# Stick-breaking attention: logits as 64-row matmuls per head, causal mask added on the Vector engine, banks regrouped by head parity

A Trainium2 kernel in Tile, reviewed for correctness before it was run.

## The reference

~~~python
import math
import jax, jax.numpy as jnp
from jax import lax
import numpy as np
D_MODEL = 1024
BATCH = 1
SEQ = 256
DEPTH = 4
CHUNK = 64
N_MIXERS = 3
N_RET = (DEPTH + 2) // 3
N_CONV = (DEPTH + 1) // 3
N_SB = DEPTH // 3
RET_HEADS = 4
RET_DK = D_MODEL // RET_HEADS
RET_DV = 2 * D_MODEL // RET_HEADS
ROPE_BASE = 10000.0
CONV_WIDTH = 31
SB_HEADS = 16
SB_DH = D_MODEL // SB_HEADS
SB_BLOCK = 128
D_FF = 4 * D_MODEL
EPS = 1e-6
kernel_name = "hybrid_ret_conv_stickbreak_trunk"
def rms_norm(x, w):
    xf = x.astype(jnp.float32)
    y = xf * lax.rsqrt(jnp.mean(xf * xf, axis=-1, keepdims=True) + EPS)
    return (y * w.astype(jnp.float32)).astype(x.dtype)
def layer_norm(x, w, b):
    xf = x.astype(jnp.float32)
    mu = jnp.mean(xf, axis=-1, keepdims=True)
    var = jnp.mean(jnp.square(xf - mu), axis=-1, keepdims=True)
    y = (xf - mu) * lax.rsqrt(var + EPS)
    return y * w.astype(jnp.float32) + b.astype(jnp.float32)
def apply_rotary(t, seq_len):
    half = t.shape[-1] // 2
    inv_freq = ROPE_BASE ** (-jnp.arange(half, dtype=jnp.float32) / half)
    ang = jnp.arange(seq_len, dtype=jnp.float32)[:, None] * inv_freq[None, :]
    cos = jnp.cos(ang)[:, None, :]
    sin = jnp.sin(ang)[:, None, :]
    t1, t2 = t[..., :half], t[..., half:]
    return jnp.concatenate([t1 * cos - t2 * sin, t1 * sin + t2 * cos], axis=-1)
def retention_chunkwise(q, k, v):
    b, s, h, _ = q.shape
    n = s // CHUNK
    def to_chunks(t):
        return t.reshape(b, n, CHUNK, h, -1).transpose(1, 0, 3, 2, 4)
    log_g = jnp.log(1.0 - jnp.exp2(-5.0 - jnp.arange(h, dtype=jnp.float32)))
    idx = jnp.arange(CHUNK, dtype=jnp.float32)
    intra_decay = jnp.exp(log_g[:, None, None] * jnp.abs(idx[:, None] - idx[None, :]))
    q_decay = jnp.exp(log_g[:, None] * (idx + 1.0))[..., None]
    k_decay = jnp.exp(log_g[:, None] * (CHUNK - 1.0 - idx))[..., None]
    chunk_decay = jnp.exp(log_g * CHUNK)[:, None, None]
    def step(state, inp):
        qc, kc, vc = inp
        scores = jnp.einsum('bhcd,bhsd->bhcs', qc, kc) * intra_decay
        out = (jnp.einsum('bhcs,bhse->bhce', scores, vc)
               + jnp.einsum('bhcd,bhde->bhce', qc * q_decay, state))
        state = state * chunk_decay + jnp.einsum('bhsd,bhse->bhde', kc * k_decay, vc)
        return state, out
    state0 = jnp.zeros((b, h, q.shape[-1], v.shape[-1]), jnp.float32)
    _, out = lax.scan(step, state0, (to_chunks(q), to_chunks(k), to_chunks(v)))
    return out.transpose(1, 0, 3, 2, 4).reshape(b, s, h, -1)
def retention_mixer(xn, w_in, q_gain, k_gain, gn_w, gn_b, w_out):
    b, s, _ = xn.shape
    proj = xn @ w_in
    q, k, v, g = jnp.split(proj, [D_MODEL, 2 * D_MODEL, 4 * D_MODEL], axis=-1)
    q = rms_norm(q.reshape(b, s, RET_HEADS, RET_DK), q_gain).astype(jnp.float32)
    k = rms_norm(k.reshape(b, s, RET_HEADS, RET_DK), k_gain).astype(jnp.float32)
    v = v.reshape(b, s, RET_HEADS, RET_DV).astype(jnp.float32)
    q = apply_rotary(q, s)
    k = apply_rotary(k, s) * (RET_DK ** -0.5)
    y = retention_chunkwise(q, k, v)
    mu = jnp.mean(y, axis=-1, keepdims=True)
    var = jnp.mean(jnp.square(y - mu), axis=-1, keepdims=True)
    y = (y - mu) * lax.rsqrt(var + EPS)
    y = y * gn_w.astype(jnp.float32).reshape(RET_HEADS, RET_DV) + gn_b.astype(jnp.float32).reshape(RET_HEADS, RET_DV)
    y = y.reshape(b, s, 2 * D_MODEL).astype(xn.dtype)
    return (jax.nn.silu(g) * y) @ w_out
def conformer_conv_mixer(xn, pw1_w, pw1_b, dw_w, dw_b, ln_w, ln_b, pw2_w, pw2_b):
    h = xn @ pw1_w + pw1_b
    a, gate = jnp.split(h, 2, axis=-1)
    h = a * jax.nn.sigmoid(gate)
    h = lax.conv_general_dilated(
        h, dw_w[:, None, :].astype(h.dtype), window_strides=(1,),
        padding=[(CONV_WIDTH - 1, 0)],
        dimension_numbers=('NWC', 'WIO', 'NWC'),
        feature_group_count=D_MODEL) + dw_b
    h = layer_norm(h, ln_w, ln_b)
    h = jax.nn.silu(h).astype(xn.dtype)
    return h @ pw2_w + pw2_b
def stick_breaking_mixer(xn, w_in, q_gain, k_gain, w_out):
    b, s, _ = xn.shape
    proj = xn @ w_in
    q, k, v = jnp.split(proj, 3, axis=-1)
    q = rms_norm(q.reshape(b, s, SB_HEADS, SB_DH), q_gain).astype(jnp.float32).transpose(0, 2, 1, 3)
    k = rms_norm(k.reshape(b, s, SB_HEADS, SB_DH), k_gain).astype(jnp.float32).transpose(0, 2, 1, 3)
    v = v.reshape(b, s, SB_HEADS, SB_DH).astype(jnp.float32).transpose(0, 2, 1, 3)
    scale = SB_DH ** -0.5
    outs = []
    for b0 in range(0, s, SB_BLOCK):
        kend = b0 + SB_BLOCK
        z = jnp.einsum('bhqd,bhkd->bhqk', q[:, :, b0:kend], k[:, :, :kend]) * scale
        t_idx = b0 + jnp.arange(SB_BLOCK)
        s_idx = jnp.arange(kend)
        mask = s_idx[None, :] < t_idx[:, None]
        log_1mb = jnp.where(mask, jax.nn.log_sigmoid(-z), 0.0)
        log_w = jax.nn.log_sigmoid(z) + lax.cumsum(log_1mb, axis=3, reverse=True) - log_1mb
        a = jnp.where(mask, jnp.exp(log_w), 0.0)
        outs.append(jnp.einsum('bhqk,bhkd->bhqd', a, v[:, :, :kend]))
    y = jnp.concatenate(outs, axis=2).transpose(0, 2, 1, 3).reshape(b, s, D_MODEL).astype(xn.dtype)
    return y @ w_out
def squared_relu_mlp(xn, w1, w2):
    h = jax.nn.relu(xn @ w1)
    return (h * h) @ w2
def setup_inputs(seed: int = 0) -> dict:
    key = jax.random.key(seed)
    ks = iter(jax.random.split(key, 32))
    f32 = jnp.float32
    def nrm(shape, scale):
        return jax.random.normal(next(ks), shape, f32) * scale
    def gain(shape):
        return 1.0 + 0.02 * jax.random.normal(next(ks), shape, f32)
    D = D_MODEL
    return {
        "x": jax.random.normal(next(ks), (BATCH, SEQ, D), f32),
        "norm_mix": gain((DEPTH, D)),
        "norm_ffn": gain((DEPTH, D)),
        "ret_w_in": nrm((N_RET, D, 6 * D), D ** -0.5),
        "ret_q_norm": gain((N_RET, RET_DK)),
        "ret_k_norm": gain((N_RET, RET_DK)),
        "ret_gn_w": gain((N_RET, 2 * D)),
        "ret_gn_b": nrm((N_RET, 2 * D), 0.01),
        "ret_w_out": nrm((N_RET, 2 * D, D), (2 * D) ** -0.5),
        "conv_pw1_w": nrm((N_CONV, D, 2 * D), D ** -0.5),
        "conv_pw1_b": nrm((N_CONV, 2 * D), 0.01),
        "conv_dw_w": nrm((N_CONV, CONV_WIDTH, D), CONV_WIDTH ** -0.5),
        "conv_dw_b": nrm((N_CONV, D), 0.01),
        "conv_ln_w": gain((N_CONV, D)),
        "conv_ln_b": nrm((N_CONV, D), 0.01),
        "conv_pw2_w": nrm((N_CONV, D, D), D ** -0.5),
        "conv_pw2_b": nrm((N_CONV, D), 0.01),
        "sb_w_in": nrm((N_SB, D, 3 * D), D ** -0.5),
        "sb_q_norm": gain((N_SB, SB_DH)),
        "sb_k_norm": gain((N_SB, SB_DH)),
        "sb_w_out": nrm((N_SB, D, D), D ** -0.5),
        "ffn_w1": nrm((DEPTH, D, D_FF), D ** -0.5),
        "ffn_w2": nrm((DEPTH, D_FF, D), D_FF ** -0.5),
        "final_norm": gain((D,)),
    }
def reference(x, norm_mix, norm_ffn,
              ret_w_in, ret_q_norm, ret_k_norm, ret_gn_w, ret_gn_b, ret_w_out,
              conv_pw1_w, conv_pw1_b, conv_dw_w, conv_dw_b, conv_ln_w, conv_ln_b, conv_pw2_w, conv_pw2_b,
              sb_w_in, sb_q_norm, sb_k_norm, sb_w_out,
              ffn_w1, ffn_w2, final_norm):
    for i in range(DEPTH):
        kind = i % N_MIXERS
        j = i // N_MIXERS
        h = rms_norm(x, norm_mix[i])
        if kind == 0:
            m = retention_mixer(h, ret_w_in[j], ret_q_norm[j], ret_k_norm[j],
                                ret_gn_w[j], ret_gn_b[j], ret_w_out[j])
        elif kind == 1:
            m = conformer_conv_mixer(h, conv_pw1_w[j], conv_pw1_b[j], conv_dw_w[j], conv_dw_b[j],
                                     conv_ln_w[j], conv_ln_b[j], conv_pw2_w[j], conv_pw2_b[j])
        else:
            m = stick_breaking_mixer(h, sb_w_in[j], sb_q_norm[j], sb_k_norm[j], sb_w_out[j])
        x = x + m
        x = x + squared_relu_mlp(rms_norm(x, norm_ffn[i]), ffn_w1[i], ffn_w2[i])
    return rms_norm(x, final_norm)
_drawn_inputs = setup_inputs
def setup_inputs(seed=0):
    import zlib
    import numpy as np
    out = dict(_drawn_inputs(seed))
    spreads = {}
    factors = {'ret_q_norm': 3.941,
     'ret_k_norm': 3.81,
     'ret_gn_w': 3.886,
     'ret_gn_b': 7.832,
     'conv_pw1_b': 8.0,
     'conv_dw_b': 5.859,
     'conv_ln_w': 5.426,
     'conv_ln_b': 8.0,
     'conv_pw2_b': 7.444,
     'sb_q_norm': 28.374,
     'sb_k_norm': 27.884,
     'final_norm': 8.431}
    for name, (base, spread) in spreads.items():
        noise = np.random.default_rng([zlib.crc32(name.encode()), seed]).standard_normal(out[name].shape)
        drawn = base * np.exp(spread * noise) if base else spread * noise
        out[name] = __import__('jax').numpy.asarray(drawn.astype(out[name].dtype))
    for name, factor in factors.items():
        out[name] = (out[name] * factor).astype(out[name].dtype)
    return out
~~~

## The kernel before

This version passed the check below.

Parts that the change does not touch are left out, as marked.

~~~python
import numpy as np
from contextlib import ExitStack
import concourse.bass as bass
import concourse.tile as tile
from concourse import mybir
from concourse._compat import with_exitstack
F32 = mybir.dt.float32
F32R = mybir.dt.float32r
I32 = mybir.dt.int32
AF = mybir.ActivationFunctionType
ALU = mybir.AluOpType
AX = mybir.AxisListType
P = 128
D = 1024
S = 256
DFF = 4096
DEPTH = 4
NM = 3
RH = 4
DK = 256
DV = 512
CH = 64
CW = 31
SH = 16
DH = 64
EPS = 1e-6
DST = 6
SB_ORDER = (
    "p00 p01 r p02 p03 p10 n0 p11 p12 p13 t0 p20 n1 l0 s0 p21 w02 p22 p23 n2 w00 t1 p30 l1 p31 p32 s1"
    " w01 w12 p33 w10 t2 w11 v00 n3 l2 s2 v01 w22 v02 v03 t3 w20 v10 l3 v11 s3 w32 w21 v12 v13 w31 w30"
    " m0 m1",
    "m2 m3",
)
TP = dict(
# ... lines 35 to 40 left out
MANUAL = {mybir.EngineType.DVE, mybir.EngineType.PE, mybir.EngineType.Pool, mybir.EngineType.Activation}
NEG = -1e30
def _b_pair(name, l, c0, nkb):
    return [(name, l, "b", kb, c0) for kb in range(nkb)]
def _plan():
    u = []
    for i in range(DEPTH):
# ... lines 48 to 68 left out
        else:
            for b in range(4):
                u += [("sb_w_in", j, "qk", kb, b * 256) for kb in range(4)]
            for c in range(2):
                u += [("sb_w_in", j, "a", kb, 2 * D + c * 512) for kb in range(4)]
# ... lines 74 to 79 left out
            u += _b_pair("ffn_w2", i, p * 256, 8)
    return u
PLAN = _plan()
NUNIT = len(PLAN)
UPC = 2
NCHUNK = NUNIT // UPC
def _pack_weights(inp):
    out = np.empty((NCHUNK, P, UPC * 1024), np.float32)
    for n, (name, l, kind, kb, c0) in enumerate(PLAN):
        w = inp[name][l]
        nk, nc_ = (4, 256) if kind == "b" else (2, 512)
        blk = w[kb * nk * P : (kb + 1) * nk * P]
        if kind == "qk":
            blk = np.concatenate([blk[:, c0 : c0 + 256], blk[:, D + c0 : D + c0 + 256]], axis=1)
        else:
            blk = blk[:, c0 : c0 + nc_]
        o = out[n // UPC, :, (n % UPC) * 1024 : (n % UPC + 1) * 1024]
        o.reshape(P, nk, nc_)[...] = blk.reshape(nk, P, nc_).transpose(1, 0, 2)
    return out
def _param_cols():
    off, cols = 0, {}
    def add(key, n):
        nonlocal off
        cols[key] = off
        off += n
    add("norm_mix", DEPTH * 8)
    add("norm_ffn", DEPTH * 8)
    add("final", 8)
    for j in range(2):
        add(("rq", j), 2)
        add(("rk", j), 2)
        add(("gw", j), 16)
        add(("gb", j), 16)
    add("pw1b", 16)
    add("dww", 8 * CW)
    add("dwb", 8)
    add("lnw", 8)
    add("lnb", 8)
    add("pw2b", 8)
    add("sqe", 1)
    add("sqo", 1)
    add("sk", 1)
    return cols, off
PCOL, NPCOL = _param_cols()
NP0 = 2 * DEPTH * 8
def _pack_params(inp):
    out = np.zeros((P, NPCOL), np.float32)
    def put(key, vec):
        v = vec.reshape(-1, P).T
        out[:, PCOL[key] : PCOL[key] + v.shape[1]] = v
    put("norm_mix", inp["norm_mix"])
    put("norm_ffn", inp["norm_ffn"])
    put("final", inp["final_norm"])
    for j in range(2):
        put(("rq", j), inp["ret_q_norm"][j])
        put(("rk", j), inp["ret_k_norm"][j])
        put(("gw", j), inp["ret_gn_w"][j])
        put(("gb", j), inp["ret_gn_b"][j])
    put("pw1b", inp["conv_pw1_b"][0])
    dw = inp["conv_dw_w"][0]
    for t in range(8):
        out[:, PCOL["dww"] + t * CW : PCOL["dww"] + (t + 1) * CW] = dw[:, t * P : (t + 1) * P].T
    put("dwb", inp["conv_dw_b"][0])
    put("lnw", inp["conv_ln_w"][0])
    put("lnb", inp["conv_ln_b"][0])
    put("pw2b", inp["conv_pw2_b"][0])
    out[:DH, PCOL["sqe"]] = inp["sb_q_norm"][0]
    out[DH:, PCOL["sqo"]] = inp["sb_q_norm"][0]
    out[:DH, PCOL["sk"]] = inp["sb_k_norm"][0]
    out[DH:, PCOL["sk"]] = inp["sb_k_norm"][0]
    return out
def _const_cols():
    off, cols = 0, {}
    for key, n in [
        ("id", P), ("neg", P), ("U", P), ("m1", P), ("sc", 4), ("o32", 32), ("sel", 4),
        ("cos", S), ("sin", S), ("D", RH * 384),
    ]:
        cols[key] = off
        off += n
    return cols, off
CCOL, NCCOL = _const_cols()
def _consts():
    out = np.zeros((P, NCCOL), np.float32)
    def put(key, a):
        out[:, CCOL[key] : CCOL[key] + a.shape[1]] = a
    r = np.arange(P)
    put("id", np.eye(P))
    put("neg", np.where(r[:, None] >= r[None, :], NEG, 0.0))
    put("U", np.where(r[:, None] >= r[None, :], -1.0, 0.0))
    put("m1", np.full((P, P), -1.0))
    put("o32", np.full((P, 32), 1 / DK))
    put("sel", (r[:, None] // 32 == np.arange(4)[None, :]) / 32)
    put("sc", np.tile(np.array([[1 / 1024, 1 / 512, 1 / 256, 1 / 128]]), (P, 1)))
    half = DK // 2
    inv = np.float32(10000.0) ** (-np.arange(half, dtype=np.float32) / np.float32(half))
    ang = (np.arange(S, dtype=np.float32)[None, :] * inv[:, None].astype(np.float32)).astype(np.float32)
    put("cos", np.cos(ang.astype(np.float64)))
    put("sin", np.sin(ang.astype(np.float64)))
    t = np.arange(S)
    key, tok = t[:, None], t[None, :]
    same = key // CH == tok // CH
    for h in range(RH):
        lg = np.log(1.0 - 2.0 ** (-5.0 - h))
        m = np.where(same, np.exp(lg * np.abs(tok - key)), np.where(key < tok, np.exp(lg * (tok - key)), 0.0))
        out[:, CCOL["D"] + h * 384 : CCOL["D"] + h * 384 + 256] = m[:P]
        out[:, CCOL["D"] + h * 384 + 256 : CCOL["D"] + (h + 1) * 384] = m[P:, P:]
    return out
def v3(ap, a, b):
    return ap.rearrange("p (a b) -> p a b", a=a, b=b)
class Trunk:
    def __init__(self, ctx, tc, xT, w, prm, cst, out):
        self.tc, self.nc = tc, tc.nc
        self.w_d, self.out_d, self.x_d = w, out, xT
        pool = lambda name, bufs, **k: ctx.enter_context(tc.tile_pool(name=name, bufs=bufs, **k))
        self.cp = pool("cp", 1)
        self.raw = pool("raw", 3)
        self.wp = pool("wp", 5)
# ... lines 197 to 202 left out
        self.acc_p = pool("acc", 4, space=bass.MemoryType.PSUM)
        self.mis_p = pool("mis", 4, space=bass.MemoryType.PSUM)
        self.n = 0
        self.un = 0
        self.rawt = None
        nc = self.nc
        self.prm0 = self.cp.tile([P, NP0], F32, name="prm0", tag="prm0")
        self.prm = self.cp.tile([P, NPCOL - NP0], F32, name="prm", tag="prm")
        self.cst = self.cp.tile([P, NCCOL], F32, name="cst", tag="cst")
        self.rawt = self.raw.tile([P, UPC * 1024], F32, name="raw0", tag="raw")
        self.ones = self.cp.tile([P, 512], mybir.dt.bfloat16, name="ones", tag="ones")
# ... lines 214 to 216 left out
        for p in range(4):
            t = self.cp.tile([P, 512], F32, name=f"x{p}", tag=f"x{p}")
            nc.sync.dma_start(t, xT[:, p * 512 : (p + 1) * 512])
            self.x.append(t)
            if p == 0:
                nc.sync.dma_start(self.prm0, prm[:, :NP0])
            s = slice(p * 512, (p + 1) * 512)
            nc.sync.dma_start(self.rawt[:, s], w[0][:, s])
        self.raw1 = self.raw.tile([P, UPC * 1024], F32, name="raw1", tag="raw")
# ... lines 226 to 230 left out
        self.cst_d = cst
        self.id = self.c("id", P)
    def warm(self, n):
        ps = self.mis()
        for _ in range(n):
            self.tc.keep_in_program_order(
                self.nc.tensor.matmul(ps, self.ones[:, :P], self.ones, start=True, stop=True, skip_group_check=True)
            )
    def nm(self, s):
        self.n += 1
        return f"{s}_{self.n}"
    def c(self, key, n, o=0):
        return self.cst[:, CCOL[key] + o : CCOL[key] + o + n]
    def p(self, key, o=0, n=1):
        a = PCOL[key] + o
        return self.prm0[:, a : a + n] if a < NP0 else self.prm[:, a - NP0 : a - NP0 + n]
    def sc(self, k):
        return self.c("sc", 1, {1024: 0, 512: 1, 256: 2, 128: 3}[k])
    def acc(self):
        return self.acc_p.tile([P, 512], F32, name=self.nm("acc"), tag="acc")
    def mis(self):
        return self.mis_p.tile([P, 512], F32, name=self.nm("mis"), tag="mis")
    def bigt(self, dt=F32):
        return self.big.tile([P, 512], dt, name=self.nm("big"), tag="big")
    def tmp(self, n=512, dt=F32):
        return self.t2.tile([P, 512], dt, name=self.nm("t2"), tag="t2")[:, :n]
    def col(self, n, tag):
        return self.colp.tile([P, n], F32, name=self.nm(tag), tag=tag)
    def unit(self, key):
        nc = self.nc
        assert PLAN[self.un] == key, (PLAN[self.un], key)
        o = self.un % UPC
        if o == 0 and self.un:
            self.rawt = self.raw1
            if self.un > UPC:
                self.rawt = self.raw.tile([P, UPC * 1024], F32, name=self.nm("raw"), tag="raw")
# ... lines 267 to 275 left out
        hi = self.wp.tile([P, 1024], F32R, name=self.nm("wh"), tag="wh")
        lo = self.wp.tile([P, 1024], F32R, name=self.nm("wl"), tag="wl")
        n = 512 if self.un < UPC else 1024
        for i in range(0, 1024, n):
            s = slice(i, i + n)
            nc.scalar.copy(hi[:, s], src[:, s])
            nc.vector.tensor_sub(lo[:, s], src[:, s], hi[:, s])
# ... lines 283 to 286 left out
    def split(self, src, eng="act"):
        nc = self.nc
        o = self.bigt(F32R)
        (nc.scalar.copy if eng == "act" else nc.vector.tensor_copy)(o[:, :S], src)
        nc.vector.tensor_sub(o[:, S:], src, o[:, :S])
        return o
    def rsqrt(self, m, n, tag):
# ... lines 294 to 306 left out
        return y
    def colsum(self, dst, src, sc, start=True, stop=True):
        return self.nc.tensor.matmul(dst, src, sc, start=start, stop=stop, skip_group_check=True)
    def bcast(self, cols, tag, bufs=2):
        nc = self.nc
        ps = self.mis()
        for t in range(2):
            nc.tensor.matmul(
                ps[:, t * P : (t + 1) * P], cols[:, t : t + 1].to_broadcast([P, P]), self.id, start=True, stop=True
            )
        b = self.bc.tile([P, S], F32, name=self.nm(tag), tag=tag, bufs=bufs)
        nc.scalar.copy(b, ps[:, :S])
        return b
    def b2(self, b):
        return b.unsqueeze(1).to_broadcast([P, 2, S])
    def norm_begin(self):
        self.z = [None] * 8
        self.sq = None
    def norm_pair(self, p, wkey, wo, sq=True):
        nc = self.nc
        x = self.x[p]
        if wkey is not None:
            for j in range(2):
                s = slice(j * S, (j + 1) * S)
                wc = self.p(wkey, wo + 2 * p + j)
                z = self.zp.tile([P, 512], F32R, name=self.nm("z"), tag=f"z{2 * p + j}")
                nc.scalar.activation(out=z[:, :S], in_=x[:, s], func=AF.Copy, scale=wc)
                nc.vector.scalar_tensor_tensor(
                    out=z[:, S:], in0=x[:, s], scalar=wc, in1=z[:, :S], op0=ALU.mult, op1=ALU.subtract
                )
                self.z[2 * p + j] = z
        if sq:
            self.norm_sq(p)
    def norm_sq(self, p):
        nc = self.nc
        q = self.tmp()
        nc.scalar.activation(out=q, in_=self.x[p], func=AF.Square)
        if self.sq is None:
            self.sq = q
        else:
            a = self.tmp()
            (nc.vector if p == 3 and self.quick else nc.gpsimd).tensor_add(a, self.sq, q)
            self.sq = a
    def norm_r(self, halves=True):
        nc = self.nc
        sq, n = self.sq, 2
        if halves:
            sq, n = self.tmp(S), 1
            nc.gpsimd.tensor_add(sq, self.sq[:, :S], self.sq[:, S:])
        ps = self.mis()
        for t in range(2):
            for j in range(n):
                self.colsum(ps[:, t : t + 1], sq[:, j * S + t * P : j * S + (t + 1) * P], self.sc(1024), j == 0, j == n - 1)
        m = self.col(2, "rm")
        nc.vector.tensor_scalar(out=m, in0=ps[:, :2], scalar1=EPS, scalar2=None, op0=ALU.add)
# ... lines 362 to 366 left out
    def mm_b(self, ps, w, acts, k0, first, last, before=None):
        nc = self.nc
        wh, wl = v3(w[0], 4, 256), v3(w[1], 4, 256)
        for kk in range(4):
            if before is not None:
# ... lines 372 to 374 left out
            for m in range(2):
                o = ps[:, m * S : (m + 1) * S]
                cs = slice(m * P, (m + 1) * P)
                st = first and kk == 0 and m == 0
                en = last and kk == 3
                kw = dict(skip_group_check=True)
                nc.tensor.matmul(o, wh[:, kk, cs], ah, start=st, stop=False, **kw)
                nc.tensor.matmul(o, wh[:, kk, cs], al, start=False, stop=False, **kw)
                nc.tensor.matmul(o, wl[:, kk, cs], ah, start=False, stop=en, **kw)
    def mm_n(self, ps, w, acts, k0, first, last, ms):
        nc = self.nc
        wh, wl = v3(w[0], 4, 256), v3(w[1], 4, 256)
        kw = dict(skip_group_check=True)
        for kk in range(4):
            a = acts(k0 + kk)
            for m in ms:
                o = ps[m][:, :S]
                cs = slice(m * P, (m + 1) * P)
                nc.tensor.matmul(o, wh[:, kk, cs], a[:, :S], start=first and kk == 0, stop=False, **kw)
                nc.tensor.matmul(o, wh[:, kk, cs], a[:, S:], start=False, stop=False, **kw)
                nc.tensor.matmul(o, wl[:, kk, cs], a[:, :S], start=False, stop=last and kk == 3, **kw)
    def mm_w(self, ps, w, acts, k0, first, last):
        nc = self.nc
        wh, wl = v3(w[0], 4, 256), v3(w[1], 4, 256)
        kw = dict(skip_group_check=True)
        for kk in range(4):
            a = acts(k0 + kk)
            for m in range(2):
                cs = slice(m * P, (m + 1) * P)
                nc.tensor.matmul(ps[m], wh[:, kk, cs], a, start=first and kk == 0, stop=False, **kw)
                nc.tensor.matmul(ps[m][:, :S], wl[:, kk, cs], a[:, :S], start=False, stop=last and kk == 3, **kw)
    def pair_b(self, name, l, c0, acts, nkb=2):
        ps = self.acc()
# ... lines 408 to 411 left out
    def pair_w(self, name, l, c0, acts, nkb=2):
# ... lines 413 to 418 left out
        for m in range(2):
            s = slice(m * S, (m + 1) * S)
            nc.scalar.copy(o[:, s], ps[m][:, S:])
            nc.vector.tensor_add(o[:, s], ps[m][:, :S], o[:, s])
# ... lines 423 to 556 left out
    def retention(self, j, nxt):
# ... lines 558 to 657 left out
        for h in range(RH):
            yb = [self.mis(), self.mis()]
            for d in range(4):
# ... lines 661 to 666 left out
                nc.tensor.matmul(o, vl[:, ds], a0[:, :S], start=False, stop=False, **kw)
                nc.tensor.matmul(o[:, P:], v1[:, ds], a1, start=False, stop=True, **kw)
            sq = []
            for e in range(2):
                s = self.tmp()
                nc.scalar.activation(out=s, in_=yb[e], func=AF.Square)
                sq.append(s)
            ss = self.tmp()
            nc.gpsimd.tensor_add(ss, sq[0], sq[1])
            sh = self.tmp(S)
            nc.gpsimd.tensor_add(sh, ss[:, :S], ss[:, S:])
            vr = self.mis()
            for t in range(2):
                self.colsum(vr[:, t : t + 1], sh[:, t * P : (t + 1) * P], self.sc(512))
            m = self.col(2, "vm2")
            fh = v3(fq, 2, 4)[:, :, h]
            nc.vector.tensor_mul(m, vr[:, :2], v3(fq2, 2, 4)[:, :, h])
            nc.vector.tensor_scalar(out=m, in0=m, scalar1=EPS, scalar2=None, op0=ALU.add)
            rs = self.rsqrt(m, 2, "v")
            G = self.col(2, "G")
            nc.vector.tensor_mul(G, rs, fh)
            sg = []
            for p in range(2):
                ps = self.pair_b("ret_w_in", j, 4 * D + h * DV + p * 256, self.zs)
                t = self.tmp()
                nc.vector.tensor_mul(v3(t, 2, S), v3(ps, 2, S), self.b2(rb))
                s = self.bigt()
                nc.scalar.activation(out=s, in_=t, func=AF.Silu)
                sg.append(s)
                if p == 0:
                    Gb = self.bcast(G, "Gb")
            for e in range(2):
                u = self.tmp()
                nc.vector.tensor_mul(v3(u, 2, S), v3(yb[e], 2, S), self.b2(Gb))
                a = self.tmp()
                for f in range(2):
                    cc = h * 4 + e * 2 + f
                    s = slice(f * S, (f + 1) * S)
                    nc.scalar.activation(
                        out=a[:, s], in_=u[:, s], func=AF.Identity,
                        scale=self.p(("gw", j), cc), bias=self.p(("gb", j), cc),
                    )
                pr = self.tmp()
                nc.vector.tensor_mul(pr, a, sg[e])
                y += [self.split(pr[:, :S], "dve"), self.split(pr[:, S:], "dve")]
        self.out_proj("ret_w_out", j, y, 4, 2, nxt)
    def out_proj(self, name, l, y, nkb, group, nxt, bias=None, before=None):
# ... lines 714 to 716 left out
        def evac(p, ps):
# ... lines 718 to 720 left out
            else:
                for f in range(2):
                    s = slice(f * S, (f + 1) * S)
                    nc.vector.scalar_tensor_tensor(
                        out=x[:, s], in0=ps[:, s], scalar=self.p(bias, 2 * p + f), in1=x[:, s],
# ... lines 726 to 729 left out
    def mm_a(self, ps, w, kb):
        nc = self.nc
        wh, wl = v3(w[0], 2, 512), v3(w[1], 2, 512)
        for kk in range(2):
            k = kb * 2 + kk
            z = self.zs(k)
            zh, zl = z[:, :S], z[:, S:]
            for t in range(2):
                s = slice(t * P, (t + 1) * P)
                nc.tensor.matmul(ps[t], zh[:, s], wh[:, kk], start=k == 0, stop=False, skip_group_check=True)
                nc.tensor.matmul(ps[t], zh[:, s], wl[:, kk], start=False, stop=False, skip_group_check=True)
                nc.tensor.matmul(ps[t], zl[:, s], wh[:, kk], start=False, stop=k == 7, skip_group_check=True)
    def conv(self, j, nxt):
        nc = self.nc
# ... lines 744 to 748 left out
        for i in range(0, len(todo), 4):
            d = self.bigt()
            grp = todo[i : i + 4]
            while grp:
# ... lines 753 to 755 left out
                nc.gpsimd.tensor_mul(
                    v3(d[:, o : o + n * P], n, P), self.id.unsqueeze(1).to_broadcast([P, n, P]),
                    self.p("dww", t * CW + w, n).unsqueeze(2).to_broadcast([P, n, P]),
                )
                for e in range(n):
                    dgs[t, w + e] = d[:, o + e * P : o + (e + 1) * P]
                grp = grp[n:]
        def gate_in(p, pg):
            u, sg = self.tmp(), self.tmp()
            nc.vector.tensor_mul(v3(u, 2, S), v3(pg, 2, S), self.b2(rb))
            for f in range(2):
                s = slice(f * S, (f + 1) * S)
                nc.scalar.activation(out=sg[:, s], in_=u[:, s], func=AF.Sigmoid, bias=self.p("pw1b", 8 + 2 * p + f))
            return sg
        def glu(p, pa, sg):
            va = self.tmp()
            nc.vector.tensor_mul(v3(va, 2, S), v3(pa, 2, S), self.b2(rb))
            for f in range(2):
                s = slice(f * S, (f + 1) * S)
                o = self.bigt()
                nc.gpsimd.memset(o[:, : CW - 1], 0.0)
                nc.vector.scalar_tensor_tensor(
# ... lines 778 to 781 left out
        with self.tc.manual_schedule(engines={mybir.EngineType.PE, mybir.EngineType.DVE}):
            w = [self.unit(("conv_pw1_w", j, "b", kb, c)) for c in (D, 0) for kb in range(2)]
            pg, pa = self.acc(), self.acc()
            self.mm_b(pg, w[0], self.zs, 0, True, False)
            self.mm_b(pg, w[1], self.zs, 4, False, True, lambda kk: self.norm_r(False) if kk == 3 else None)
            self.mm_b(pa, w[2], self.zs, 0, True, False)
            rb = self.bcast(self.r, "rb")
            sg = gate_in(0, pg)
            self.mm_b(pa, w[3], self.zs, 4, False, True)
            glu(0, pa, sg)
        for p in range(1, 4):
# ... lines 793 to 798 left out
        db = lambda t: self.p("dwb", t)
        kw = dict(skip_group_check=True)
        cc = [self.bigt() for _ in range(8)]
        halves = lambda t: (t()[:, :S], t()[:, :S])
        r0, r1, r4, r5 = halves(self.mis), halves(self.bigt), halves(self.bigt), halves(self.bigt)
        r6, r7, pb2, pb3 = self.acc()[:, :S], self.acc()[:, :S], self.acc(), self.acc()
        pb2, pb3, pb5 = pb2[:, :S], pb3[:, :S], pb2[:, S:]
# ... lines 806 to 814 left out
        def tap_pool(t, w, a, first=False, bias=False):
            pr = a if first else self.prp.tile([P, S], F32, name=self.nm("pr"), tag="pr")
            if bias:
                nc.scalar.activation(out=pr, in_=tap(t, w), func=AF.Identity, scale=wc(t, w), bias=db(t))
            else:
                nc.scalar.activation(out=pr, in_=tap(t, w), func=AF.Copy, scale=wc(t, w))
            if not first:
                nc.gpsimd.tensor_add(a, a, pr)
        def tap_pe(t, w, o, first, last):
            nc.tensor.matmul(o, dgs[t, w], tap(t, w), start=first, stop=last, **kw)
        L = {"n": 0}
        def stats(d):
            nc.scalar.activation(out=cc[d][:, S:], in_=cc[d][:, :S], func=AF.Square)
            n = L["n"]
            L["n"] += 1
            for t in range(2):
                for e in range(2):
                    i = t * 2 + e
                    self.colsum(
                        L["st"][:, i : i + 1], cc[d][:, e * S + t * P : e * S + (t + 1) * P], self.sc(1024),
                        n == 0 and i == 0, n == 7,
                    )
        def sum_1():
            nc.gpsimd.tensor_add(cc[1][:, :S], r1[0], r1[1])
        def shift_a():
            L["ps"] = self.mis()
            for t in range(2):
                self.colsum(L["ps"][:, t : t + 1], cc[1][:, t * P : (t + 1) * P], self.sc(128))
        def shift_b():
            s0 = self.col(2, "lns")
            nc.vector.tensor_copy(s0, L["ps"][:, :2])
            L["s"] = self.bcast(s0, "Gb")
            L["st"] = self.mis()
        def shift_c():
            nc.gpsimd.tensor_sub(cc[1][:, :S], cc[1][:, :S], L["s"])
# ... lines 850 to 870 left out
        NP = CW - PE5
        tpe = {}
        for n, (t, w) in enumerate(todo):
            tpe[t, w] = TP["pe2"] + 0.432 * n + (TP["pe3"] if n >= CW else 0) + (TP["pe5"] if n >= 2 * CW else 0)
        for w in range(CW):
# ... lines 876 to 900 left out
        at(TP["fi6"] + 0.01, fin, 7, r7, None)
        at(TP["fi3"], fin_pe, 3, pb3)
        at(TP["st6"], stats, 6)
        at(TP["st6"] + 0.01, stats, 7)
        at(TP["st3"], stats, 3)
        at(TP["fi5"], fin_5)
        at(TP["st5"], stats, 5)
        with self.tc.manual_schedule(engines=MANUAL):
            for _, _, f, a in sorted(ev, key=lambda x: x[:2]):
                f(*a)
            st = L["st"]
        sv = self.col(4, "lnv")
        nc.vector.tensor_copy(sv, st[:, :4])
        mean, msq = v3(sv, 2, 2)[:, :, 0], v3(sv, 2, 2)[:, :, 1]
        mc, m2, m = self.col(2, "lnc"), self.col(2, "lnm2"), self.col(2, "lnm")
        nc.vector.tensor_copy(mc, mean)
        self.warm(2)
        mb = self.bcast(mc, "lnb", 1)
        self.warm(2)
        nc.vector.tensor_mul(m2, mean, mean)
        nc.vector.scalar_tensor_tensor(out=m, in0=msq, scalar=EPS, in1=m2, op0=ALU.add, op1=ALU.subtract)
        rs = self.rsqrt(m, 2, "v")
        for d in range(8):
            nc.gpsimd.tensor_sub(cc[d][:, :S], cc[d][:, :S], mb)
        rsb = self.bcast(rs, "lnr", 1)
        self.warm(9)
        y = []
        for p in range(4):
            for f in range(2):
                d = 2 * p + f
                u, yp = self.tmp(S), self.tmp(S)
                nc.vector.tensor_mul(u, cc[d][:, :S], rsb)
                nc.scalar.activation(out=yp, in_=u, func=AF.Silu, scale=self.p("lnw", d), bias=self.p("lnb", d))
                y.append(self.split(yp, "act" if d % 2 else "dve"))
        self.out_proj("conv_pw2_w", j, y, 2, 4, nxt, bias="pw2b")
    def stick(self, j, nxt):
        nc = self.nc
        self.table("natural_log_exp_and_others")
        kw = dict(skip_group_check=True)
        Ur, m1r, idr, negr = (self.cp.tile([P, P], F32R, name=f"{k}r", tag=f"{k}r") for k in ("U", "m1", "id", "neg"))
        for t, key in ((Ur, "U"), (m1r, "m1"), (idr, "id"), (negr, "neg")):
            nc.vector.tensor_copy(t, self.c(key, P))
        G = {}
        def proj(b, kb):
            if kb == 0:
                G["p", b] = self.acc(), self.acc()
            w = self.unit(("sb_w_in", j, "qk", kb, b * 256))
            self.mm_a(G["p", b], w, kb)
        def rnorm():
            self.norm_r(False)
            G["r64"], G["rr"] = self.col(2, "r64"), self.col(4, "rr")
            nc.vector.tensor_scalar(out=G["r64"], in0=self.r2, scalar1=1.0 / DH, scalar2=None, op0=ALU.mult)
            rr = v3(G["rr"], 2, 2)
            nc.vector.tensor_scalar(out=rr[:, :, 0], in0=self.r, scalar1=DH ** -0.5, scalar2=None, op0=ALU.mult)
            nc.vector.tensor_copy(rr[:, :, 1], self.r)
        def norm(b):
            pss = G["p", b]
            m = self.col(16, "qkm")
            for t in range(2):
                sq = self.tmp()
                nc.scalar.activation(out=sq, in_=pss[t], func=AF.Square)
                ss = self.col(8, f"sbs{t}")
                nc.vector.tensor_reduce(out=ss, in_=v3(sq, 8, DH), op=ALU.add, axis=AX.X)
                nc.vector.tensor_scalar(
                    out=m[:, t * 8 : t * 8 + 8], in0=ss, scalar1=G["r64"][:, t : t + 1], scalar2=EPS,
                    op0=ALU.mult, op1=ALU.add,
                )
            rs = self.rsqrt(m, 16, "qk")
            f = self.col(16, "sbf")
            nc.vector.tensor_mul(v3(f, 4, 4), v3(rs, 4, 4), G["rr"].unsqueeze(2).to_broadcast([P, 4, 4]))
            for t in range(2):
                sc = self.tmp()
                nc.vector.tensor_mul(
                    v3(sc, 8, DH), v3(pss[t], 8, DH), f[:, t * 8 : t * 8 + 8].unsqueeze(2).to_broadcast([P, 8, DH])
                )
                G["sc", b, t] = sc
        def trans(b):
            for isk in range(2):
                pt = self.mis()
                for pr in range(2):
                    for t in range(2):
                        nc.tensor.transpose(
                            pt[:, pr * S + t * P : pr * S + (t + 1) * P],
                            G["sc", b, t][:, isk * S + pr * P : isk * S + (pr + 1) * P], self.id,
                        )
                if isk:
                    G["k", b] = self.bigt()
                    nc.scalar.activation(out=G["k", b], in_=pt, func=AF.Copy, scale=self.p("sk"))
                else:
                    G["q", b] = self.bigt(), self.bigt()
                    for e, g in enumerate(("sqe", "sqo")):
                        nc.scalar.activation(out=G["q", b][e], in_=pt, func=AF.Copy, scale=self.p(g))
        def logits(b):
            z2, z0, z1 = self.mis(), self.mis(), self.mis()
            zb = G["z", b] = [z0, z1, z2]
            kT, qT = G["k", b], G["q", b]
            for h in range(4):
                pr, e = divmod(h, 2)
                nc.tensor.matmul(
                    zb[2][:, h * P : (h + 1) * P], kT[:, pr * S + P : (pr + 1) * S],
                    qT[e][:, pr * S + P : (pr + 1) * S], start=h == 0, stop=False, **kw,
                )
            nc.tensor.matmul(v3(zb[2], 4, P), idr, negr.unsqueeze(1).to_broadcast([P, 4, P]), start=False, stop=True, **kw)
            for pr in range(2):
                for e in range(2):
                    nc.tensor.matmul(
                        zb[pr][:, e * S : (e + 1) * S], kT[:, pr * S : pr * S + P],
                        qT[e][:, pr * S : (pr + 1) * S], start=e == 0, stop=False, **kw,
                    )
                nc.tensor.matmul(
                    v3(zb[pr], 2, S)[:, :, :P], idr, negr.unsqueeze(1).to_broadcast([P, 2, P]),
                    start=False, stop=True, **kw,
                )
        def soft(b):
            zb = G["z", b]
            for i in (2, 0, 1):
                ab, ex, ln, l = self.tmp(), self.tmp(), self.tmp(), self.tmp()
                nc.scalar.activation(out=ab, in_=zb[i], func=AF.Abs)
                nc.scalar.activation(out=ex, in_=ab, func=AF.Exp, scale=-1.0)
                nc.scalar.activation(out=ln, in_=ex, func=AF.Ln, bias=1.0)
                nc.vector.scalar_tensor_tensor(out=l, in0=zb[i], scalar=0.0, in1=ln, op0=ALU.max, op1=ALU.add)
                lh, ll = self.bigt(F32R), self.bigt(F32R)
                nc.vector.tensor_copy(lh, l)
                nc.vector.tensor_sub(ll, l, lh)
                G["l", b, i] = lh, ll
        def weights(b, i):
            zb = G["z", b]
            for x in G["l", b, i]:
                nc.tensor.matmul(zb[i], Ur, x, start=False, stop=True, **kw)
            if i < 2:
                o = v3(zb[i], 2, S)[:, :, P:]
                for x in G["l", b, 2]:
                    nc.tensor.matmul(o, m1r, v3(x[:, i * S : (i + 1) * S], 2, P), start=False, stop=True, **kw)
            G["A", b, i] = self.bigt()
            nc.scalar.activation(out=G["A", b, i], in_=zb[i], func=AF.Exp)
        def values(cb, kb):
            if kb == 0:
                G["pv", cb] = self.acc(), self.acc()
            pv = G["pv", cb]
            w = self.unit(("sb_w_in", j, "a", kb, 2 * D + cb * 512))
            self.mm_a(pv, w, kb)
            if kb == 3:
                for t in range(2):
                    G["v", cb, t] = self.bigt()
                    nc.scalar.activation(out=G["v", cb, t], in_=pv[t], func=AF.Copy, scale=self.r[:, t : t + 1])
        def mix(b):
            A = [G["A", b, i] for i in range(3)]
            yb = self.mis()
            for h in range(4):
                pr, e = divmod(h, 2)
                hd = b * 4 + h
                vs = slice((hd % 8) * DH, (hd % 8 + 1) * DH)
                o = yb[e * DH : (e + 1) * DH, pr * S : (pr + 1) * S]
                nc.tensor.matmul(
                    o, G["v", hd // 8, 0][:, vs], A[pr][:, e * S : (e + 1) * S], start=True, stop=False, **kw
                )
                nc.tensor.matmul(
                    o[:, P:], G["v", hd // 8, 1][:, vs], A[2][:, h * P : (h + 1) * P], start=False, stop=True, **kw
                )
            G["y"] += [self.split(yb[:, :S]), self.split(yb[:, S:])]
        G["y"] = []
        table = {
            "p": proj, "r": rnorm, "n": norm, "t": trans, "l": logits, "s": soft, "w": weights, "v": values, "m": mix
        }
        def go(steps):
            for step in steps.split():
                table[step[0]](*(int(c) for c in step[1:]))
        def between(kb):
            if kb == 1:
                go(SB_ORDER[1])
        with self.tc.manual_schedule(engines={mybir.EngineType.PE}):
            go(SB_ORDER[0])
            self.out_proj("sb_w_out", j, G["y"], 2, 4, nxt, before=between)
    def run(self):
        self.epsc = self.cp.tile([P, 1], F32, name="epsc", tag="epsc")
        self.table("silu_and_others")
        self.quick = False
        self.norm_begin()
        for p in range(4):
            self.norm_pair(p, "norm_mix", 0, False)
        for i in range(DEPTH):
            kind, j = i % NM, i // NM
            self.quick = False
            (self.retention, self.conv, self.stick)[kind](j, ("norm_ffn", i * 8))
            self.quick = (i + 1) % NM == 1
            self.ffn(i, ("norm_mix", (i + 1) * 8) if i + 1 < DEPTH else None)
        self.final()
@with_exitstack
def trunk_kernel(ctx: ExitStack, tc: tile.TileContext, *args):
    Trunk(ctx, tc, *args).run()
def kernel(**inputs):
    import concourse.bacc as _bacc
    from concourse.bass_utils import run_bass_kernel_spmd as _run
    inp = {k: np.asarray(a) for k, a in inputs.items()}
    xT = np.ascontiguousarray(inp["x"][0].T.reshape(8, P, S).transpose(1, 0, 2).reshape(P, 8 * S))
    arrays = {
        "in_x": xT,
        "in_w": _pack_weights(inp),
        "in_prm": _pack_params(inp),
        "in_cst": _consts(),
    }
    nc = _bacc.Bacc("TRN2", target_bir_lowering=False, num_devices=1)
    args = [
        nc.dram_tensor(n, a.shape, mybir.dt.from_np(a.dtype), kind="ExternalInput").ap() for n, a in arrays.items()
    ]
    args.append(nc.dram_tensor("out_0", (S, D), F32, kind="ExternalOutput").ap())
    with tile.TileContext(nc, schedule_with_timeline_sim=True) as tc:
        trunk_kernel(tc, *args)
    r = _run(nc, [arrays], core_ids=[0])
# ... lines 1110 to 1112 left out
~~~

## The change

The q and k tiles hold two heads on partitions 0-63 and 64-127, so each head's logits can contract over its own 64 rows. This replaces the earlier scheme of two zero-padded q copies with full 128-row contractions. Matmuls of the two row halves are interleaved so that they can share the array, and each half keeps its own PSUM bank for the first key block. The causal mask moves from identity matmuls to Vector-engine adds in PSUM, which removes two constant tiles and three mask matmuls per group. The consumers follow the new order, by parity and then by pair.

~~~diff
--- before.py
+++ after.py
@@ -115,10 +115,9 @@
     add("dwb", 8)
     add("lnw", 8)
     add("lnb", 8)
     add("pw2b", 8)
-    add("sqe", 1)
-    add("sqo", 1)
+    add("sq", 1)
     add("sk", 1)
     return cols, off
 PCOL, NPCOL = _param_cols()
 NP0 = 2 * DEPTH * 8
@@ -142,10 +141,10 @@
     put("dwb", inp["conv_dw_b"][0])
     put("lnw", inp["conv_ln_w"][0])
     put("lnb", inp["conv_ln_b"][0])
     put("pw2b", inp["conv_pw2_b"][0])
-    out[:DH, PCOL["sqe"]] = inp["sb_q_norm"][0]
-    out[DH:, PCOL["sqo"]] = inp["sb_q_norm"][0]
+    out[:DH, PCOL["sq"]] = inp["sb_q_norm"][0]
+    out[DH:, PCOL["sq"]] = inp["sb_q_norm"][0]
     out[:DH, PCOL["sk"]] = inp["sb_k_norm"][0]
     out[DH:, PCOL["sk"]] = inp["sb_k_norm"][0]
     return out
 def _const_cols():
@@ -936,10 +935,10 @@
     def stick(self, j, nxt):
         nc = self.nc
         self.table("natural_log_exp_and_others")
         kw = dict(skip_group_check=True)
-        Ur, m1r, idr, negr = (self.cp.tile([P, P], F32R, name=f"{k}r", tag=f"{k}r") for k in ("U", "m1", "id", "neg"))
-        for t, key in ((Ur, "U"), (m1r, "m1"), (idr, "id"), (negr, "neg")):
+        Ur, m1r = (self.cp.tile([P, P], F32R, name=f"{k}r", tag=f"{k}r") for k in ("U", "m1"))
+        for t, key in ((Ur, "U"), (m1r, "m1")):
             nc.vector.tensor_copy(t, self.c(key, P))
         G = {}
         def proj(b, kb):
             if kb == 0:
@@ -982,36 +981,35 @@
                         nc.tensor.transpose(
                             pt[:, pr * S + t * P : pr * S + (t + 1) * P],
                             G["sc", b, t][:, isk * S + pr * P : isk * S + (pr + 1) * P], self.id,
                         )
-                if isk:
-                    G["k", b] = self.bigt()
-                    nc.scalar.activation(out=G["k", b], in_=pt, func=AF.Copy, scale=self.p("sk"))
-                else:
-                    G["q", b] = self.bigt(), self.bigt()
-                    for e, g in enumerate(("sqe", "sqo")):
-                        nc.scalar.activation(out=G["q", b][e], in_=pt, func=AF.Copy, scale=self.p(g))
+                G["qk"[isk], b] = self.bigt()
+                nc.scalar.activation(out=G["qk"[isk], b], in_=pt, func=AF.Copy, scale=self.p(("sq", "sk")[isk]))
         def logits(b):
-            z2, z0, z1 = self.mis(), self.mis(), self.mis()
-            zb = G["z", b] = [z0, z1, z2]
+            zb = G["z", b] = [self.mis(), self.mis(), self.mis()]
             kT, qT = G["k", b], G["q", b]
-            for h in range(4):
-                pr, e = divmod(h, 2)
+            def near(pr, e):
+                r = slice(e * DH, (e + 1) * DH)
                 nc.tensor.matmul(
-                    zb[2][:, h * P : (h + 1) * P], kT[:, pr * S + P : (pr + 1) * S],
-                    qT[e][:, pr * S + P : (pr + 1) * S], start=h == 0, stop=False, **kw,
-                )
-            nc.tensor.matmul(v3(zb[2], 4, P), idr, negr.unsqueeze(1).to_broadcast([P, 4, P]), start=False, stop=True, **kw)
-            for pr in range(2):
-                for e in range(2):
-                    nc.tensor.matmul(
-                        zb[pr][:, e * S : (e + 1) * S], kT[:, pr * S : pr * S + P],
-                        qT[e][:, pr * S : (pr + 1) * S], start=e == 0, stop=False, **kw,
-                    )
+                    zb[e][:, pr * S : (pr + 1) * S], kT[r, pr * S : pr * S + P], qT[r, pr * S : (pr + 1) * S],
+                    start=pr == 0, stop=False, **kw,
+                )
+            def far(pr, e):
+                r = slice(e * DH, (e + 1) * DH)
+                o = (2 * e + pr) * P
                 nc.tensor.matmul(
-                    v3(zb[pr], 2, S)[:, :, :P], idr, negr.unsqueeze(1).to_broadcast([P, 2, P]),
-                    start=False, stop=True, **kw,
-                )
+                    zb[2][:, o : o + P], kT[r, pr * S + P : (pr + 1) * S], qT[r, pr * S + P : (pr + 1) * S],
+                    start=pr == 0 and e == 0, stop=False, **kw,
+                )
+            far(0, 0), near(0, 1), far(1, 0)
+            far(0, 1), near(0, 0), far(1, 1)
+            near(1, 0), near(1, 1)
+            neg = self.c("neg", P)
+            z = v3(zb[2], 4, P)
+            nc.vector.tensor_add(z, z, neg.unsqueeze(1).to_broadcast([P, 4, P]))
+            for e in range(2):
+                z = v3(zb[e], 2, S)[:, :, :P]
+                nc.vector.tensor_add(z, z, neg.unsqueeze(1).to_broadcast([P, 2, P]))
         def soft(b):
             zb = G["z", b]
             for i in (2, 0, 1):
                 ab, ex, ln, l = self.tmp(), self.tmp(), self.tmp(), self.tmp()
@@ -1051,12 +1049,12 @@
                 hd = b * 4 + h
                 vs = slice((hd % 8) * DH, (hd % 8 + 1) * DH)
                 o = yb[e * DH : (e + 1) * DH, pr * S : (pr + 1) * S]
                 nc.tensor.matmul(
-                    o, G["v", hd // 8, 0][:, vs], A[pr][:, e * S : (e + 1) * S], start=True, stop=False, **kw
+                    o, G["v", hd // 8, 0][:, vs], A[e][:, pr * S : (pr + 1) * S], start=True, stop=False, **kw
                 )
                 nc.tensor.matmul(
-                    o[:, P:], G["v", hd // 8, 1][:, vs], A[2][:, h * P : (h + 1) * P], start=False, stop=True, **kw
+                    o[:, P:], G["v", hd // 8, 1][:, vs], A[2][:, (2 * e + pr) * P : (2 * e + pr + 1) * P], start=False, stop=True, **kw
                 )
             G["y"] += [self.split(yb[:, :S]), self.split(yb[:, S:])]
         G["y"] = []
         table = {
~~~

## The check

The check is the build for the chip, then a run in the instruction-level simulator with its race detector on. The run must end, and the outputs must be finite and agree with the reference within bounds. The ways it can end:

A. it passes
B. a data race: two accesses to the same memory (SBUF, PSUM or DRAM) that nothing orders, a PSUM bank conflict among them
C. a semaphore race: a wait that different increments can meet, or an increment or clear that is not ordered with a wait and can change what the wait sees
D. deadlock or hang: instructions wait on each other for ever, whether the build finds the cycle, the simulator stops, or the run times out
E. NaN or inf turns up in an output or on the way
F. wrong values: finite, but they differ from the reference by more than the check allows
G. a read of memory that was never written or still holds another tile's data, or an access out of bounds
H. the build refuses the kernel: no space, an operand or instruction that the hardware rules do not allow, or a check of the builder such as low-precision accumulation
I. the chip stops the program with an error

## The review, before the run

**Least trusted: two row halves sharing bank `zb[2]`.** Row half `e` writes `zb[e]` alone, but all four `far` calls write `zb[2]`. Issue order as (rows, bank) is (0,2), (64,1), (0,2), (64,2), (0,0), (64,2), (0,0), (64,1). The only neighbouring pair with different rows and the same bank is `far(1, 0)` then `far(0, 1)`.

The Trainium skill's page "PSUM — Partial Sum Buffer" says two row tiles must not write one bank and quadrant at once. No semaphore separates this pair.
- `far(0, 1)` needs rows 64-127, which `near(0, 1)` holds for 256 columns.
- In that time rows 0-63 run two 128-column matmuls, `far(0, 0)` and `far(1, 0)`.
- By column counts, `far(1, 0)` ends no later than `near(0, 1)`, and PE order is fixed by `manual_schedule(engines={mybir.EngineType.PE})`.
- Weight loading makes the margin thin. A detector that treats row tiles as unordered would report this pair.

**Written bits.** `near` starts at `pr == 0`. `near(0, e)` clears bank `e`, and `near(1, e)` finds clear bits in its columns and overwrites. `far` starts only at `far(0, 0)`, which is issued first. M is 128, so every quadrant and all 512 columns of the three banks are written and marked.

**Mask written by DVE, then accumulated onto.** `weights` later runs `nc.tensor.matmul(zb[i], Ur, x, start=False, ...)`. DVE writes leave the bits alone. They were set by the logits matmuls, so the accumulation lands on z plus mask. A seed into clear bits would be overwritten, but that is not the case here.

**No `stop=True` before the read.** `skip_group_check=True` is kept. Columns 0-127 of each `mix` output were already read after `stop=False` in the version that passed.

**Ordering.** Each `tensor_add` on `zb` depends on its matmuls through the tile. ACT's `Abs` and DVE's max depend on the add, and `weights` depends on all of them. Each add has one PSUM input; `neg` is in SBUF and starts at partition 0.

**Indices.**
- `pt` holds head `2*pr+e` at rows `e*64` and columns `pr*S`, which matches `kT[r, pr*S : ...]`.
- `zb[2]` block `2e+pr` matches `x[:, i*S:(i+1)*S]` in `weights` with `i = e`; its two 128-blocks are `pr` = 0 and 1, like the two halves of `zb[e]`.
- `mix` reads `A[e][:, pr*S:...]` and `A[2][:, (2*e+pr)*P:...]`, which agree.
- The mask covers all four blocks of `zb[2]` and the first 128 queries of each half of `zb[e]`. Those are the diagonal blocks.

**Parameters.** `sq` fills both partition halves, like `sk`. `"qk"[isk]` gives `q` for 0 and `k` for 1. Host packing and lookup both use `PCOL`.

**Slots.**
- `mis` has 4 slots and each `logits` still takes 3.
- At `l1` only `zb[1]` of group 0 is still held, since `w02` and `w00` come earlier and `w01` later. That leaves 3 slots, as before.
- First writes now go 2, 1, 0 instead of 2, 0, 1. All three are needed before `l` ends either way.
- `big` use falls from three tiles to two per `trans`; the order of `tmp` writes is unchanged.

**Numerics.** The dropped rows were products with zero. Masked entries are about -1e30, so `Exp(-|z|)` gives 0, `Ln` gives 0, `l` is 0 and the final `Exp` gives 0. There is no infinity. q and k stay fp32.

**Build.** Operands start at partition 0 or 64, which are legal row positions, and each `lhsT`/`rhs` pair matches. Column tiling at partition 64 was already in use in `mix`; fp32 row tiling is not seen elsewhere in the code shown, so a small risk remains.

A 79%, B 10%, C 1%, D 2%, E 1%, F 3%, G 1%, H 3%, I 0%

Forecast: A

## The result

The version failed with a data race.

~~~text
PsumBankConflict: PSUM bank conflict (core 0): PE WRITE(mis_1402_7711) and the earlier PE WRITE(mis_1402_7711) both use PSUM bank 5, partitions 0-31, and nothing orders them: the earlier instruction is PE instruction #4365 and engine PE is only synchronized with PE instructions through #4350. PSUM collision: two Tensor Engine matmuls from different row tiles (stationary operands at SBUF partitions 0 and 64, tiling mode 64x128) write the same PSUM bank quadrant (partitions 0-127 and 0-127) without ordering. The PE array runs different row tiles of one tiling mode concurrently; on trn2 this is NRT error 1004 (PSUM_COLLISION) at 4 or more fp32 columns per matmul and silently wrong sums at 1-2 columns. Order the two with a semaphore wait, or put them on different banks. (neuron-cc's scheduler fences such pairs, in a pass concourse does not run; Tile serializes the accesses to each PSUM bank.)
Prior Instruction I-7714 :  PE Matmult out=[dt.float32@mis_1402_7711_set+128:[[512, 128], [1, 128]]] in=[dt.float32@big_1382_7653_set+384:[[512, 64], [1, 128]], dt.float32@big_1384_7660_set+384:[[512, 64], [1, 128]]] start_tensor_calc=False stop_tensor_calc=False tile_size=(64, 128) tile_position=(0, 0) 
Current Instruction I-7715 :  PE Matmult out=[dt.float32@mis_1402_7711_set+256:[[512, 128], [1, 128]]] in=[dt.float32@big_1382_7653_set+32896:[[512, 64], [1, 128]], dt.float32@big_1384_7660_set+32896:[[512, 64], [1, 128]]] start_tensor_calc=False stop_tensor_calc=False tile_size=(64, 128) tile_position=(64, 0) 
~~~

## The repair

A later version passed the same check. Against the failing version:

~~~diff
--- before.py
+++ after.py
@@ -994,27 +994,28 @@
                     start=pr == 0, stop=False, **kw,
                 )
             def far(pr, e):
                 r = slice(e * DH, (e + 1) * DH)
                 o = (2 * e + pr) * P
                 nc.tensor.matmul(
                     zb[2][:, o : o + P], kT[r, pr * S + P : (pr + 1) * S], qT[r, pr * S + P : (pr + 1) * S],
                     start=pr == 0 and e == 0, stop=False, **kw,
                 )
+            def mask(z):
+                n = z.shape[1]
+                nc.vector.tensor_add(z, z, self.c("neg", P).unsqueeze(1).to_broadcast([P, n, P]))
             far(0, 0), near(0, 1), far(1, 0)
-            far(0, 1), near(0, 0), far(1, 1)
-            near(1, 0), near(1, 1)
-            neg = self.c("neg", P)
-            z = v3(zb[2], 4, P)
-            nc.vector.tensor_add(z, z, neg.unsqueeze(1).to_broadcast([P, 4, P]))
-            for e in range(2):
-                z = v3(zb[e], 2, S)[:, :, :P]
-                nc.vector.tensor_add(z, z, neg.unsqueeze(1).to_broadcast([P, 2, P]))
+            mask(v3(zb[2][:, :S], 2, P))
+            near(0, 0), near(1, 1)
+            mask(v3(zb[1], 2, S)[:, :, :P])
+            near(1, 0), far(0, 1), far(1, 1)
+            mask(v3(zb[0], 2, S)[:, :, :P])
+            mask(v3(zb[2][:, S:], 2, P))
         def soft(b):
             zb = G["z", b]
             for i in (2, 0, 1):
                 ab, ex, ln, l = self.tmp(), self.tmp(), self.tmp(), self.tmp()
                 nc.scalar.activation(out=ab, in_=zb[i], func=AF.Abs)
                 nc.scalar.activation(out=ex, in_=ab, func=AF.Exp, scale=-1.0)
                 nc.scalar.activation(out=ln, in_=ex, func=AF.Ln, bias=1.0)
                 nc.vector.scalar_tensor_tensor(out=l, in0=zb[i], scalar=0.0, in1=ln, op0=ALU.max, op1=ALU.add)
                 lh, ll = self.bigt(F32R), self.bigt(F32R)
~~~

## Why

**The fault.** The new `logits` gives each head its own 64 rows, with `r = slice(e * DH, (e + 1) * DH)`. The stationary operands therefore start at partition 0 for `e = 0` and 64 for `e = 1`, which are two row tiles. `near` keeps them apart by writing `zb[e]`. `far` does not, because all four calls write `zb[2][:, o : o + P]`.

**The pair in the message.**
- With `o = (2 * e + pr) * P`, `far(1, 0)` writes at column 128. It reads `kT` at column `1*256 + 128 = 384` from row 0. That is the prior instruction: `_set+128`, input `_set+384`, `tile_position=(0, 0)`.
- `far(0, 1)` writes at column 256. It reads from row 64, column 128, which is `64*512 + 128 = 32896`. That is the current instruction: `_set+256`, input `_set+32896`, `tile_position=(64, 0)`.

The columns differ, but bank and quadrants are the same, and the collision rule goes by bank and quadrant.

**Why nothing orders them.** The two calls follow each other on one engine:

`far(0, 0), near(0, 1), far(1, 0)`
`far(0, 1), near(0, 0), far(1, 1)`

All the Vector adds come after the eighth matmul, so no other engine touches `zb[2]` in between. `manual_schedule` fixes the order of issue on PE, but it adds no wait for completion. The message says so: the earlier one is #4365, and PE is synchronized with PE only through #4350. The sentence "Tile serializes the accesses to each PSUM bank" did not yield a wait for these two matmuls of one engine.

The version before was safe here because its operands spanned all 128 rows, so there was only one row tile.

**The repair.** Two things together remove the fault:
- Both `e = 0` `far` calls come before the `e = 1` ones, as they already did in the failing version. That `far(0, 1), far(1, 1)` also move to the end of the matmuls is not needed for the ordering.
- `mask(v3(zb[2][:, :S], 2, P))` stands between the two groups. It adds onto columns 0-255, which `far(0, 0)` and `far(1, 0)` wrote, so the Vector engine must wait for both. `far(0, 1)` then writes a bank that the Vector engine has just used, so PE must wait for that add.

The row-0 writes to `zb[2]` are thus complete before the first row-64 write to `zb[2]` starts. This covers every pair of `far` calls from different row tiles, the reported one included. It is a cure: the ordering is real, through the Vector engine, and no check is switched off. The wait instructions are not printed. They are inferred from the data dependence, the tracking by bank and the passing run.

**Lines that do not matter to the fault.** Splitting out a `mask` helper, the new order of the `near` calls, and the places of the `zb[0]` and `zb[1]` masks order nothing in `zb[2]`. In `logits` each of those two banks is written from only one row tile. The three `near` calls after the first mask give PE work while the add runs; that they were put there for speed is a guess.

A smaller change would keep the order of the matmuls and the masks of the `near` banks at the end, split the `zb[2]` mask, and put its first half between `far(1, 0)` and `far(0, 1)` (not run).

**Not settled.** Only the first conflict is shown. `far(0, 0)` against `far(0, 1)`, `far(1, 0)` against `far(1, 1)` and `far(0, 0)` against `far(1, 1)` lacked a semaphore too; whether the detector would report them is unknown. The failing version's numbers were not compared either.

## On a chip

It can do harm on trn2: the Trainium skill's page "PSUM — Partial Sum Buffer" reports error 1004 for two TensorE writes from different row tiles into one bank and quadrant at 4 or more fp32 columns, and each write here has 128. Whether these two overlap in time on a chip is not shown, since the first could drain before the second reaches the bank; nothing in the code guarantees that it does.

## The review in hindsight

The review found the exact pair, "`far(1, 0)` then `far(0, 1)`", cited the rule, and wrote "No semaphore separates this pair." It even said that a detector treating row tiles as unordered would report it. It then gave B 10% and forecast A.

The step that went wrong is "By column counts, `far(1, 0)` ends no later than `near(0, 1)`, and PE order is fixed by `manual_schedule(engines={mybir.EngineType.PE})`". That puts an estimate of duration and an issue order where a completion wait is needed. The check has a race detector and looks for ordering, so timing could not close the doubt. By the review's own count the two sides come to 256 columns each, which leaves hardly any margin even as timing.

Looking only at neighbours also hid that the other cross-row `far` pairs lacked a wait too.

The code goes most of the way without a run. From `far(0, 0)` to `near(1, 1)` there are eight PE matmuls and no instruction of another engine, so only a wait of PE on its own earlier matmul or an explicit drain could order `far(1, 0)` and `far(0, 1)`; the code writes neither, and the message shows that the build added none. The Vector adds that could have done so all stand after the last matmul.

The review's checks of indices, written bits and slots are not contradicted by the run, which stopped at the conflict. The repair keeps that indexing and passes.

## What to carry to other kernels

When a matmul is cut into row tiles (contraction over fewer than 128 partitions at different start partitions), list for each PSUM bank which row tiles write it. Two different ones of one tiling mode that write the same bank and quadrant need a semaphore wait or an explicit drain between them, or separate banks, even when their columns do not overlap. Program order on the Tensor Engine and estimates of matmul length do not count as that wait. An instruction of another engine can supply it if it waits for the first group and the second group waits for it; in the passing version the mask add stands in that place.
